# A change to a kernel

A Trainium2 kernel in raw Bass. Each change is traced through the code before it is run; then its result is given, and at the end why.

## The inputs

From the reference program:

~~~python
D_MODEL = 1024
BATCH = 1
SEQ = 512
DEPTH = 1
HEAD_DIM = 64
N_ATTN_HEADS = 8
ATTN_WIDTH = N_ATTN_HEADS * HEAD_DIM
N_SGU_GROUPS = 8
SGU_GROUP_DIM = 64
SGU_WIDTH = N_SGU_GROUPS * SGU_GROUP_DIM
MIX_WIDTH = ATTN_WIDTH + SGU_WIDTH
IN_WIDTH = 3 * ATTN_WIDTH + 2 * SGU_WIDTH
DILATION_PATTERNS = ((128, 1), (512, 4), (2048, 16))
SGU_CHUNK = 128
ROPE_THETA = 500000.0
ROT_DIM = HEAD_DIM // 4
N_GROUPS = 4
EXPERTS_PER_GROUP = 8
TOP_K = 2
EXPERT_FF = 256
LN_EPS = 1e-5
NEG_INF = -1e30
DEEPNORM_ALPHA = (2 * DEPTH) ** 0.25
DEEPNORM_BETA = (8 * DEPTH) ** -0.25
DEPTH_2 = 2
GRID_W = 64
CTX_LEN = 256
N_EVEN = (DEPTH_2 + 1) // 2
N_ODD = DEPTH_2 // 2
EPS = 1e-6
ROPE_BASE = 10000.0
CHUNK = 128
Q_BLOCK = 128
RET_HEADS = 8
RET_DK = 64
RET_DV = 64
RET_WIDTH = RET_HEADS * RET_DV
SSD_HEADS = 8
SSD_HEADDIM = 64
SSD_INNER = SSD_HEADS * SSD_HEADDIM
SSD_GROUPS = 2
SSD_STATE = 128
SSD_CONV = 5
CONV_CH = SSD_INNER + 2 * SSD_GROUPS * SSD_STATE
MLA_HEADS = 16
def setup_inputs(seed=0):
    out = dict(first_inputs(seed))
    for name, value in second_inputs(seed + 1).items():
        if name != "x":
            out[name + "_2"] = value
    return out
def setup_inputs(seed=0):
    import zlib
    import numpy as np
    out = dict(_drawn_inputs(seed))
    spreads = {}
    factors = {'sgu_ln_b': 7.937,
     'b_group': 8.0,
     'b_expert': 8.0,
     'ssd_conv_b_2': 6.224,
     'ssd_d_2': 8.0,
     'ssd_norm_w_2': 8.0,
     'ret_gn_w_2': 8.0,
     'mla_q_norm_w_2': 8.0,
     'mla_kv_norm_w_2': 8.0,
     'final_norm_w_2': 2.79}
    for name, (base, spread) in spreads.items():
        noise = np.random.default_rng([zlib.crc32(name.encode()), seed]).standard_normal(out[name].shape)
        drawn = base * np.exp(spread * noise) if base else spread * noise
        out[name] = jnp.asarray(drawn.astype(out[name].dtype))
    for name, factor in factors.items():
        out[name] = (out[name] * factor).astype(out[name].dtype)
    return out
~~~

## The kernel

This version passes the check below. Parts that the changes do not touch are left out, as marked.

~~~python
import numpy as np
import concourse.bass as bass
from concourse import mybir
P = 128
F32 = mybir.dt.float32
F32R = mybir.dt.float32r
I32 = mybir.dt.int32
U32 = mybir.dt.uint32
NTILE = 24
ALU = mybir.AluOpType
ACT = mybir.ActivationFunctionType
AX = mybir.AxisListType.X
# ... lines 13 to 19 left out
def constants():
# ... lines 21 to 43 left out
    c = ((d >= 0) & (d <= 128)).astype(int) + ((d >= 0) & (d % 4 == 0)) + ((d >= 0) & (d % 16 == 0))
    lnc = np.array([-1e30, 0.0, np.log(2.0), np.log(3.0)], np.float32)[c]
# ... lines 46 to 58 stand in the diff
    xb_copy=("h1_T_copy", 8), cq_copy=("z_copy", 12), cqb_copy=("cq_copy", 4), ck_copy=("g_silu", 12), kp_copy=("conv_silu", 8),
    k_nope=("conv_raw", 16), scaled=("cond", 1),
# ... lines 61 to 66 left out
    pT_dve=("masked", 32), k_rope=("conv", 8), h2=("h1", 4), result=("h2", 4), combined=("logit", 4), selected=("chosen", 1),
    token_ids=("selected", 1), conv_w=("wsp_m", 1), log_a=("conv_w", 1), cums_used=("log_a", 1), neg_cum=("cums_used", 1))
class Lane:
    def __init__(self, e, own):
        self.e, self.own, self.passed, self.raised, self.tally, self.last = e, own, {}, {}, {}, None
    def wait_ge(self, sig, value):
        if value > 0 and sig.base + value > self.passed.get(sig.sem.name, 0):
            self.e.wait_ge(sig.sem, sig.base + value)
            self.passed[sig.sem.name] = sig.base + value
    def settle(self):
        if self.last:
            self.wait_ge(*self.last)
    def up(self, ins, sig):
        sig = sig or self.own
        assert sig.before is None or self.raised[sig.before[0]] == sig.before[1]
        n = self.raised[sig.name] = self.raised.get(sig.name, 0) + 1
        self.last = (sig, n)
        return ins.then_inc(sig.sem, 1)
    def tt(self, dst, a, b, op, inc=None):
        return self.up(self.e.tensor_tensor(dst, a, b, op), inc)
# ... lines 87 to 90 left out
    def stt(self, dst, a, s, b, op0, op1, inc=None):
        return self.up(self.e.scalar_tensor_tensor(dst, a, s, b, op0, op1), inc)
    def red(self, dst, a, op, neg=False, inc=None):
        return self.up(self.e.tensor_reduce(dst, a, AX, op, negate=neg), inc)
    def recip(self, dst, a, inc=None):
        return self.up(self.e.reciprocal(dst, a), inc)
    def copy(self, dst, src, inc=None):
        return self.up(self.e.tensor_copy(dst, src), inc)
    def fn(self, dst, src, f, inc=None, **kw):
        return self.up(self.e.activation(dst, src, f, **kw), inc)
    def cast(self, dst, src, inc=None):
        return self.up(self.e.copy(dst, src), inc)
    def mul(self, dst, src, by, inc=None):
        return self.up(self.e.mul(dst, src, by), inc)
    def acc(self, out, pairs, inc=None):
        for k, (l, r) in enumerate(pairs):
            ins = self.e.matmul(out, l, r, start=k == 0, stop=k == len(pairs) - 1)
        if inc:
            self.up(ins, inc)
    def each(self, outs, inc=None):
        for o, l, r in outs:
            ins = self.e.matmul(o, l, r, start=True, stop=True)
        if inc:
            self.up(ins, inc)
    def turns(self, pairs, ident, inc):
        for o, i_ in pairs:
            ins = self.e.transpose(o, i_, ident[0:i_.shape[0], 0:i_.shape[0]])
        self.up(ins, inc)
class Chain:
    def __init__(self, lane):
        self.lane = lane
    def tt(self, *a, **k):
        self.lane.settle()
        return self.lane.tt(*a, **k)
# ... lines 125 to 130 left out
    def red(self, *a, **k):
        self.lane.settle()
        return self.lane.red(*a, **k)
# ... lines 134 to 136 left out
    def copy(self, *a, **k):
        self.lane.settle()
        return self.lane.copy(*a, **k)
# ... lines 140 to 143 left out
    def __init__(self, name, sem, base, before=None):
        self.name, self.sem, self.base, self.before = name, sem, base, before
# ... lines 146 to 166 left out
def program(nc, A, out):
    S = Sems(nc, FOLLOWS)
# ... lines 169 to 171 left out
    PS = nc.alloc_psum_tensor("PS", [P, 4096], F32)
    def bk(i, n=512, at_=0):
        return PS[:, 512 * i + at_:512 * i + at_ + n]
    H, H_r = at("H", 0, 6144), at("Hr", 0, 6144, F32R)
    con, ada = at("con", 6144, 1436), at("ada", 7584, 192)
    gate, sm = at("gate", 7792, 2048), at("sm", 9840, 292)
# ... lines 178 to 180 left out
    MIX, MIXr = at("MIX", E0 + 6144, 6144), at("MIXr", E0 + 6144, 6144, F32R)
    R, X = at("R", E0 + 12288, 12288), at("X", E0 + 24576, 6144)
# ... lines 183 to 195 left out
    ident, ones, iot = C["ident"], C["ones"], C["iot"]
# ... lines 197 to 205 left out
    def piece(src, freed, hi=None):
        U.append(dict(src=src, k=src.shape[0] // P, n=src.shape[1], freed=freed, hi=hi, hi_free=None, ord=None))
# ... lines 208 to 230 left out
    W0 = A["ret_ssd_w_in_2"][0]
    WQK = len(U)
# ... lines 233 to 239 stand in the diff
        piece(W0[:, a:a + 256], done, hib[n % 2])
# ... lines 241 to 243 left out
    W1 = A["mla_w_in_2"][0]
    wuq, wukv = A["mla_w_uq_2"][0], A["mla_w_ukv_2"][0]
    def ffn_pieces(l):
# ... lines 247 to 258 left out
        for what, gs in st:
# ... lines 260 to 264 left out
            for g in gs:
                hi = wHP[l][(len(U) - FFN[l]) % 3]
                if what == "down":
                    piece(A["w_ffn_down_2"][l][256 * g:256 * g + 256, :], (S(f"down{l}"), n_dn), hi)
                else:
                    w = A["w_ffn_gate_2" if what == "gate" else "w_ffn_up_2"][l]
                    piece(w[:, 256 * g:256 * g + 256], (S(f"gu{l}"), n_gu), hi)
    ffn_pieces(0)
    MLA = len(U)
# ... lines 274 to 280 stand in the diff
        for b in range(3):
            piece(wuq[:, 768 * hf + 256 * b:768 * hf + 256 * b + 256], (S("uq"), 12 * hf + 12))
        piece(wukv[:, 1024 * hf:1024 * hf + 1024], (S("ukv"), 12 * hf + 12))
# ... lines 284 to 287 left out
    for n, u in enumerate(U):
        u["slot"], u["turn"] = n % 4, 16 * (n // 4 + 1)
# ... lines 290 to 298 left out
    def fetch(s, n, *after):
# ... lines 300 to 304 left out
        s.e.dma_start(cut(u, u["raw"]), u["src"].rearrange("(k p) n -> p k n", p=P)).then_inc(S(f"piece{u['slot']}").sem, 16)
    def landed(x, n):
        x.wait_ge(S(f"piece{U[n]['slot']}"), U[n]["turn"])
        return cut(U[n], U[n]["raw"])
# ... lines 309 to 327 left out
        a.fn(dst, src, f, inc=S("val"), **kw)
# ... lines 329 to 354 left out
        c.tt(x, x, b, ALU.add, inc=inc)
# ... lines 356 to 374 left out
    def ada_pe(p, c):
        if c < 24:
# ... lines 377 to 379 left out
            for i in range(2):
                for j in range(4):
                    k = 2 * j + i
                    ins = p.e.matmul(PS[32 * j:32 * j + 32, 512 * b:512 * b + 512], cTv[:, k, :], w[k // 4][:, k % 4, :], start=i == 0, stop=i == 1)
# ... lines 384 to 414 left out
    def begin_sp(s):
# ... lines 416 to 424 left out
        s.wait_ge(S("cond_T"), 1)
# ... lines 426 to 439 left out
    def begin_act(a):
        a.wait_ge(S("in"), 96)
        a.fn(cond, cond, ACT.Silu, inc=S("cond"))
        for k in range(8):
            a.wait_ge(S("x_T"), k + 1)
            a.cast(xH[:, k, :], bk((k + 1) % 8), inc=S("x_high"))
    def begin_dve(v):
        v.wait_ge(S("cond_T"), 1)
# ... lines 448 to 450 left out
        v.copy(bcol, bk(0, 96, 16), inc=S("bcol"))
# ... lines 452 to 477 left out
    qT = R[:, 0:2048].rearrange("p (k t) -> p k t", k=4)
    kT = R[:, 2048:4096].rearrange("p (k t) -> p k t", k=4)
    vt = R[:, 4096:6144].rearrange("p (t d) -> p t d", t=4)
    ut = R[:, 6144:8192].rearrange("p (t d) -> p t d", t=4)
# ... lines 482 to 490 left out
    def proj1_pe(p):
        p.wait_ge(S("x_low"), 8)
        def turn(i):
            p.wait_ge(S("roped1"), i + 1)
            p.wait_ge(S("qkT_copy"), i - 1)
            x = tmp[i % 2][:, 0:256]
            p.turns([(bk(6 + i % 2, 128, 128 * b), x[:, 128 * b:128 * b + 128]) for b in range(2)], ident, S("qk_T"))
# ... lines 498 to 522 left out
    def proj1_act(a):
        high(a, W_IN[0])
        for n in range(10):
# ... lines 526 to 530 left out
            for t in range(4):
# ... lines 532 to 536 left out
                a.wait_ge(S("proj1"), g + 1)
# ... lines 538 to 540 left out
                elif n < 8:
                    i = g - 16
                    a.wait_ge(S("qk_T"), i - 1)
# ... lines 544 to 552 left out
    def turned_act(a, i):
        a.wait_ge(S("qk_T"), i + 1)
# ... lines 555 to 557 left out
    def proj1_dve(v):
# ... lines 559 to 566 left out
        for n in range(10):
# ... lines 568 to 572 left out
            for t in range(4):
# ... lines 574 to 576 left out
                if n < 2:
                    v.wait_ge(S("proj1"), g + 1)
# ... lines 579 to 587 left out
            if n == 8:
                for h in range(2):
                    v.wait_ge(S("wsp_T"), h + 1)
                    v.copy(wspT[:, 4 * h:4 * h + 4, :], bk(6 + h).rearrange("p (g t) -> p g t", g=4), inc=S("wsp_copy"))
# ... lines 592 to 598 stand in the diff
    ADA_AT = range(6, 35, 8)
    def attn1_pe(p):
# ... lines 601 to 603 left out
        p.wait_ge(S("v_copy"), 8)
        p.wait_ge(S("ada_copy"), 16)
# ... lines 606 to 626 stand in the diff
                nk, x = units1[m][1] + 1, xb[m % 3]
                p.wait_ge(S("prob"), m + 1)
                p.wait_ge(S("prob_T_copy"), m - 1)
                p.turns([(bk(3 + m % 2, 128, 128 * b), x[:, 128 * b:128 * b + 128]) for b in range(nk)], ident, S("prob_T"))
# ... lines 631 to 633 left out
    def attn1_dve(v):
        c = 16
        for n in range(35):
            if n < 32:
# ... lines 638 to 640 left out
                v.wait_ge(S("score"), n + 1)
                v.wait_ge(S("prob_T"), n - 2)
# ... lines 643 to 646 left out
            if 1 <= n <= 32:
                w = 128 * units1[n - 1][1] + 128
                x, (m, l) = xb[(n - 1) % 3][:, 0:w], ml(n - 1)
                v.wait_ge(S("exp1"), n)
# ... lines 651 to 656 left out
    def attn1_act(a):
        a.wait_ge(S("gated"), 4)
        c = 16
        for n in range(35):
            if n < 32:
                w = 128 * units1[n][1] + 128
# ... lines 663 to 679 stand in the diff
                c += 1
    lnr = X[:, 1024:5120]
    wr = X[:, 0:288].rearrange("p (k n) -> p k n", k=8)
    br = X[:, 288:324]
    hT = MIX[:, 2048:6144].rearrange("p (k t) -> p k t", k=8)
    lg = X[:, 5120:5264].rearrange("p (t n) -> p t n", t=4)
    def out1_sp(s):
        s.wait_ge(S("masked"), 32)
# ... lines 688 to 692 left out
        for g in range(4):
            s.e.dma_start(wr[:, :, 4 + 8 * g:12 + 8 * g], A["w_expert"][0][g].rearrange("(k p) n -> p k n", p=P)).then_inc(S("in3").sem, 16)
# ... lines 695 to 701 stand in the diff
            p.turns([(bk(3 + k % 3, 128, 128 * t), mix1[:, t, 128 * k:128 * k + 128]) for t in range(4)], ident, S("mix_T"))
        p.wait_ge(S("mix_T_copy"), 4)
        def logits(t):
            p.wait_ge(S("h1"), t + 1)
            for b in range(2):
                p.wait_ge(S("h1_T_copy"), 2 * t + b - 1)
                p.turns([(bk(4 + b, 128, 128 * j), hl[:, t, 128 * (4 * b + j):128 * (4 * b + j) + 128]) for j in range(4)],
                        ident, S("h1_T"))
# ... lines 710 to 737 left out
    def out1_dve(v):
        def logit(t):
            v.wait_ge(S("logit_m"), t + 1)
# ... lines 741 to 781 left out
        p.acc(bk(1, 48), sel, inc=S("row_ids"))
# ... lines 783 to 789 left out
    def route_dve(v):
# ... lines 791 to 808 left out
        es, e1, o1, o2, kk8, e2 = (rt0[:, 96 + 32 * j:128 + 32 * j] for j in range(6))
# ... lines 810 to 825 left out
        c.tt(dd, m2, m1, ALU.subtract, inc=S("arg"))
# ... lines 827 to 831 left out
        v.wait_ge(S("logit_m"), 4)
        c.tt(v4d(A1), ohb, v8(o1).unsqueeze(2).to_broadcast([P, 4, 4, 8]), ALU.mult)
        c.tt(v4d(A2), ohb, v8(o2).unsqueeze(2).to_broadcast([P, 4, 4, 8]), ALU.mult)
        c.tt(AS, A1, A2, ALU.add, inc=S("chosen"))
# ... lines 836 to 891 left out
        v.ts(idx, bk(1, 48), 4096.0, None, ALU.add, inc=S("token_ids"))
# ... lines 893 to 899 stand in the diff
    sil, ab, abT = ([MIX[:, a_ + 256 * j:a_ + 256 * j + 256] for j in range(2)] for a_ in (0, 512, 1024))
    aT = AT[:, :].rearrange("p (k t) -> p k t", k=8)
    hgT = [aT[:, :, 128 * j:128 * j + 128] for j in range(2)]
    hnb0 = [aT[:, :, 256 + 128 * j:384 + 128 * j] for j in range(2)]
    hnb6 = [MIX[:, 2688:3712], MIX[:, 1152:2176]]
    TILES = [x for i in range(8) for x in (2 * i, 2 * i + 1, MORE_AT + i)]
    at_tile = {n: j for j, n in enumerate(TILES)}
    def expert_slot(n, r):
        return XSLOT[6 * (n % 2) + r if n < MORE_AT else 12 + r % 2][0]
    def more_ready(n, third_):
        return S("w_more"), 32 * (3 * (n - MORE_AT) + third_ + 1)
    def expert_piece(s, n, r):
        half = r // 2
        if n < 2:
            s.wait_ge(*XSLOT[6 * n + r][1])
        elif r < 4:
            s.wait_ge(S("up"), at_tile[n - 2] + 1)
# ... lines 917 to 922 left out
    def more_pieces(s, n, third_):
        if third_ == 1:
            s.wait_ge(S("up_half"), n - MORE_AT + 1)
        elif third_ == 2:
            s.wait_ge(S("up"), at_tile[n] + 1)
        elif n > MORE_AT:
            s.wait_ge(S("down"), 2 * at_tile[n - 1] + 2)
        else:
            s.wait_ge(*XSLOT[12][1])
# ... lines 932 to 958 left out
    def experts_pool(g):
# ... lines 960 to 965 left out
        for j in range(NTILE + 5):
            if j < NTILE:
                n = TILES[j]
                g.wait_ge(S("rows_T"), 2 * (j - 2))
# ... lines 970 to 980 left out
    def experts_pe(p):
# ... lines 982 to 988 left out
        def up(j, ks):
            n = TILES[j]
            for k in ks:
                for e in range(2):
                    w = expert_slot(n, 2 * (k // 4) + e).rearrange("p (k n) -> p k n", k=4)
                    ins = p.e.matmul(PS[64 * e:64 * e + 64, 512 * (2 + j % 2):512 * (3 + j % 2)],
                                     hgT[j % 2][:, k, 64 * e:64 * e + 64], w[:, k % 4, :], start=k == 0, stop=k == 7)
            p.up(ins, S("up" if ks[-1] == 7 else "up_half"))
        def down(j):
# ... lines 998 to 1001 left out
            for c in range(2):
                p.wait_ge(S(f"y_copy{c}"), j)
                for f in range(2):
                    for e in range(2):
                        ins = p.e.matmul(PS[64 * e:64 * e + 64, 512 * (5 + c):512 * (6 + c)],
# ... lines 1007 to 1035 left out
    def experts_act(a):
# ... lines 1037 to 1040 left out
        def rows(j):
            a.wait_ge(S("rows_T"), 2 * j + 1)
            a.wait_ge(S("up"), j - 1)
            a.cast(hgT[j % 2][:, 0:4, :], bk(0).rearrange("p (k t) -> p k t", k=4), inc=S("rowsA"))
        rows(0)
        for j in range(NTILE + 1):
            if j < NTILE:
                a.wait_ge(S("up"), j + 1)
# ... lines 1049 to 1063 left out
    def experts_dve(v):
        def rows(j):
            v.wait_ge(S("rows_T"), 2 * j + 2)
            v.wait_ge(S("up"), j - 1)
# ... lines 1068 to 1154 left out
    def qkv_pe(p):
        def project(i):
            w, t = G6[i]
            p.wait_ge(S("proj6_copy"), i - 3)
            p.wait_ge(S("tail_act"), 4 * TAIL_OF[t])
            p.wait_ge(S("tail_dve"), 4 * TAIL_OF[t])
            if w == "v":
                p.wait_ge(S("w_v"), 32)
                ws = [w_v[k // 4][:, k % 4, :] for k in range(8)]
            else:
                w0 = WQK + (2 if w == "k" else 0)
                pair = [landed(p, w0), landed(p, w0 + 1)]
                ws = [pair[k // 4][:, k % 4, :] for k in range(8)]
            p.acc(bk(i % 4), [(aT[:, k, 128 * t:128 * t + 128], ws[k]) for k in range(8)], inc=S("proj6"))
        def turn(i):
            m, x = T6.index(i), src6(i)
            p.wait_ge(*((S("roped6"), R6.index(i) + 1) if i in R6 else (S("proj6_copy"), i + 1)))
            p.wait_ge(S("qk6_copy"), m - 1)
            p.turns([(bk(4 + m % 2, 128, 128 * b), x[:, 128 * b:128 * b + 128]) for b in range(4)], ident, S("qk6_T"))
# ... lines 1174 to 1181 left out
        project(3)
        turn(2)
        project(4)
        tail(2)
        project(5)
        turn(3)
        tail(3)
        for i in range(6, 10):
# ... lines 1190 to 1210 stand in the diff
        def copy(i):
            w, t = G6[i]
            a.wait_ge(S("proj6"), i + 1)
            if i == 0:
                a.wait_ge(S("down"), 2 * NTILE)
                a.wait_ge(S("normed_T"), 4)
            if w == "q":
                m = [j for j in T6 if G6[j][0] == "q" and G6[j][1] % 2 == t % 2 and j < i]
                if m:
                    a.wait_ge(S("qk6_T"), T6.index(m[-1]) + 1)
                a.cast(qtmp[t % 2], bk(i % 4), inc=S("proj6_copy"))
            elif w == "k":
                a.mul(rk[:, t, :], bk(i % 4), 0.125, inc=S("proj6_copy"))
            else:
                if t < 4:
                    a.wait_ge(S("combined"), 4)
                a.cast(rv[:, t, :], bk(i % 4), inc=S("proj6_copy"))
        def turned(i):
# ... lines 1229 to 1231 left out
            a.wait_ge(S("qk6_T"), m + 1)
# ... lines 1233 to 1262 left out
        for i in range(10, 14):
            copy(i)
# ... lines 1265 to 1268 left out
        for i in range(14, 18):
# ... lines 1270 to 1276 stand in the diff
            v.wait_ge(S("scaled"), 4)
# ... lines 1278 to 1283 left out
            head_dve(v, t, hnb6[t % 2])
        for t in range(4):
            one(t)
            tail_dve(v, 6, aT[:, :, 128 * t:128 * t + 128], 0, 0, 1, t)
        for i in range(10, 14):
            roped(v, i)
# ... lines 1290 to 1299 stand in the diff
    gnw, snw = X[:, 3072:3584], X[:, 3584:4096]
    def qkv_sp(s):
        for n in range(2):
            fetch(s, WQK + n, (S("down"), 2 * at_tile[15] + 2))
        for b in range(2):
            s.e.dma_start(w_v[b], W0[512 * b:512 * b + 512, 1024:1536].rearrange("(k p) n -> p k n", p=P)).then_inc(S("w_v").sem, 16)
        for n in range(2, 4):
            fetch(s, WQK + n, (S("down"), 2 * NTILE))
    def qkv_pool(g):
        for t in range(4):
            if t == 0:
# ... lines 1311 to 1316 stand in the diff
        g.wait_ge(S("h2"), 4)
        for dst, src in ((dl, row(A["ret_decay_logit_2"][0].rearrange("a h -> (a h)"), 16)),
                         (dtb, row(A["ssd_dt_bias_2"][0].rearrange("a h -> (a h)"), 16)),
                         (alog, row(A["ssd_a_log_2"][0].rearrange("a h -> (a h)"), 16)),
                         (dsk, row(A["ssd_d_2"][0], 8)), (cw[0:5, :], A["ssd_conv_w_2"][0]),
# ... lines 1322 to 1327 stand in the diff
    td = X[:, 2048:2176]
# ... lines 1329 to 1333 left out
        c.tt(u, x, u, ALU.min, inc=S("arg"))
        ask(v)
        c.ts(w, u, 1.0, None, ALU.add, inc=S("arg"))
# ... lines 1337 to 1346 left out
    def softplus_act(a, u, w, lw):
        answer(a, u, u, ACT.Exp)
        answer(a, lw, w, ACT.Ln)
    def decay_dve(v):
        v.wait_ge(S("params"), 128)
# ... lines 1352 to 1358 left out
        c.tt(WW, ET, CU, ALU.subtract, inc=S("arg"))
        ask(v)
        c.ts(sA, la, -1.0, None, ALU.mult)
        v.wait_ge(S("proj6"), 10)
        for h in range(8):
# ... lines 1364 to 1375 stand in the diff
        a.wait_ge(S("arg"), n + 1)
        a.fn(WW, WW, ACT.Exp)
# ... lines 1378 to 1384 stand in the diff
    Eb = X[:, 1024:2048].rearrange("p (h i) -> p h i", h=8)
# ... lines 1386 to 1481 left out
    def ret_pe(p):
# ... lines 1483 to 1490 left out
        p.wait_ge(S("proj6_copy"), 18)
        scan_pe(p, "_r", 0, rval, lambda t: [(128 * q, 128, rqT[:, q, 128 * t:128 * t + 128]) for q in range(4)],
                lambda t: [(128 * q, 128, rk[:, t, 128 * q:128 * q + 128]) for q in range(4)], prep, lambda i: None)
    def ret_act(a):
        def side(i):
            if i == 0:
                high(a, RET)
# ... lines 1498 to 1504 stand in the diff
        a.wait_ge(S("conv_w"), 1)
        scan_act(a, "_r", 0, lambda i: None, side)
    def ret_dve(v):
        def mixed(i):
            wv = Wb[i % 2].rearrange("p (h i) -> p h i", h=8)
            pair = lambda a_, j: a_.rearrange("p (g j) i -> p g j i", j=2)[:, :, j, :]
# ... lines 1511 to 1522 left out
        v.wait_ge(S("proj6_copy"), 18)
        v.wait_ge(S("qk6_T"), 12)
# ... lines 1525 to 1529 left out
    def gnorm_pe(p):
        p.wait_ge(S("a_low"), 8)
        p.wait_ge(S("conv_w"), 1)
# ... lines 1533 to 1537 left out
    def gnorm_act(a):
        answer(a, v48, v48, ACT.Sqrt)
        for n in range(2):
            high(a, RET + n + 1)
            for t in range(6):
                a.wait_ge(S("gproj"), 6 * n + t + 1)
                if n == 0 and t == 0:
                    a.wait_ge(S("kv_r"), 10)
                a.fn(sg[:, t, 256 * n:256 * n + 256], bk(4 + (6 * n + t) % 4, 256), ACT.Silu, inc=S("g_silu"))
    def gnorm_dve(v):
        v.wait_ge(S("kv_r"), 10)
# ... lines 1549 to 1585 left out
    def conv_pe(p):
# ... lines 1587 to 1589 left out
        p.wait_ge(S("y_copy_r"), 6)
        def turn(b):
            p.wait_ge(S("conv_silu"), b + 1)
            for j, (t0, nt) in enumerate(((0, 4), (4, 2))):
                p.wait_ge(S("xb_copy"), 2 * (b - 1) + j + 1)
                p.turns([(bk(4 + j, 128, 128 * q), CSRC(b)[:, 128 * (t0 + q):128 * (t0 + q) + 128]) for q in range(nt)],
                        ident, S("xb_T"))
# ... lines 1597 to 1610 left out
    def conv_act(a):
        a.wait_ge(S("params"), 128)
        a.fn(ea, alog, ACT.Exp, inc=S("exp_a"))
# ... lines 1614 to 1751 left out
    def ssd_pool(g):
# ... lines 1753 to 1762 left out
        g.wait_ge(S("kv_s"), 10)
# ... lines 1764 to 1790 left out
    def mix_pe(p):
        p.wait_ge(S("gated_r"), 6)
        p.wait_ge(S("y_copy_s"), 6)
# ... lines 1794 to 1796 left out
        def turn(k, j):
            t0, nt = ((0, 4), (4, 2))[j]
            i = 2 * k + j
            p.wait_ge(S("mixed_T_copy"), i - 3)
            p.turns([(bk(i % 4, 128, 128 * q), mx[:, t0 + q, 128 * k:128 * k + 128]) for q in range(nt)], ident, S("mixed_T"))
# ... lines 1802 to 1809 left out
    def mix_act(a):
        def turned(k, j):
            t0, nt = ((0, 4), (4, 2))[j]
# ... lines 1813 to 1859 left out
    def ffn_pe(p, l, oT_, first_w, end):
# ... lines 1861 to 1875 left out
        for m_, (what, gs, first) in enumerate(STEPS[l]):
            if m_ == 2:
                gates_pe(p, l, 5, l == 0, TMPS[l], (7,))
            if what != "down":
                g = gs[0]
                wh, wl = parts(p, first)
                for f in range(2):
                    fs = slice(128 * f, 128 * f + 128)
                    for j, (t0, ln) in enumerate(segs):
# ... lines 1885 to 1891 left out
                        if m_ == 0:
                            p.wait_ge(S(f"a_low{l}"), (t0 + ln) // 128)
# ... lines 1894 to 2036 left out
    hn1 = [R[:, 1024 * j:1024 * j + 1024] for j in range(3)]
    aT1 = AT1[:, :].rearrange("p (k t) -> p k t", k=8)
# ... lines 2039 to 2044 stand in the diff
    ckT = X[:, 3072:4608].rearrange("p (k t) -> p k t", k=2)
# ... lines 2046 to 2072 left out
    def query_act(a, t):
        if t < 4:
            a.wait_ge(S("cq_a"), t + 1)
# ... lines 2076 to 2083 left out
    def latent_pe(p):
# ... lines 2085 to 2090 left out
        def turn_q(t):
            for h, (k0, m) in enumerate(((0, 4), (4, 2))):
                p.wait_ge(S("cq_norm"), t + 1)
                p.wait_ge(S("cqT_copy"), 2 * (t - 1) + h + 1)
                p.turns([(bk(h, 128, 128 * j), cq[:, t, 128 * (k0 + j):128 * (k0 + j) + 128]) for j in range(m)], ident, S("cq_T"))
        def turn_k(i):
            t = CK[i]
            p.wait_ge(S("ck_norm"), i + 1)
            p.wait_ge(S("ckT_copy"), i - 1)
            p.turns([(bk(5 + i % 2, 128, 128 * j), ck[:, t, 128 * j:128 * j + 128]) for j in range(2)], ident, S("ck_T"))
        p.wait_ge(S("tail_dve"), 72)
        p.wait_ge(S("tail_act"), 72)
        for t in range(4):
            p.wait_ge(S("cq_copy"), 4)
            p.wait_ge(S("cqb_copy"), t - 1)
            p.acc(bk(2 + t % 2, 256), [(aT1[:, k, 128 * t:128 * t + 128], w[:, k, :]) for k in range(8)], inc=S("cq_b"))
            if t:
                turn_q(t - 1)
        w = landed(p, MLA + 3)
        for i, t in enumerate(CK):
            p.wait_ge(*((S("ck_copy"), i - 1) if i > 1 else (S("cqb_copy"), i + 3)))
            p.acc(bk(2 + i % 2, 256), [(aT1[:, k, 128 * t:128 * t + 128], w[:, k, :]) for k in range(8)], inc=S("ckv"))
            if i == 0:
                turn_q(3)
# ... lines 2115 to 2125 stand in the diff
        def head(x, n, r):
            a.settle()
            a.fn(junk[:, 0:n], x, ACT.Square, inc=S("square"), accum_out=r)
            answer(a, r, r, ACT.Sqrt)
        a.wait_ge(S("down0"), 72)
        for t in range(4):
            a.wait_ge(S("cq_b"), t + 1)
            a.cast(cq[:, t, 512:768], bk(2 + t % 2, 256), inc=S("cqb_copy"))
            head(cq[:, t, :], 768, rr2[:, t:t + 1])
        for i, t in enumerate(CK):
# ... lines 2136 to 2144 stand in the diff
        v.wait_ge(S("norm_w_T"), 1)
        v.copy(nw[:, 0:6], bk(4, 6))
        v.copy(nw[:, 6:8], bk(4, 2, 8))
# ... lines 2148 to 2171 left out
        for i, t in enumerate(CK):
            head(ck[:, t, :], 256, rr2[:, 4 + t:5 + t], S("ck_norm"))
            if i == 0:
                turned_q(3)
            else:
# ... lines 2177 to 2183 stand in the diff
        g.wait_ge(S("ac_low0"), 11)
        g.e.dma_start(nrm[0:6, 0:128], A["mla_q_norm_w_2"][0].rearrange("(k p) -> k p", p=P)).then_inc(S("norm_w").sem, 16)
# ... lines 2186 to 2189 left out
    qTm = R[0:96, 0:4096].rearrange("p (h t) -> p h t", h=8)
    kTm = R[0:96, 4096:10240].rearrange("p (h t) -> p h t", h=8)
    vm = AT1[:, 0:3072].rearrange("p (t d) -> p t d", t=6)
    qx = [R[:, 10240:11008], R[:, 11008:11776]]
    pb = [AT1[:, 3072:3840], AT1[:, 3840:4608], R[:, 10240:11008]]
    pTm = [Z[:, 4608:6144].rearrange("p (b q) -> p b q", b=3) for Z in (AT1, X)]
    oT = MIX1[:, 0:4096].rearrange("p (k t) -> p k t", k=8)
    SC = 96.0 ** -0.5
    units2 = [(h, t) for h in range(8) for t in range(4)]
    QK2 = [("q", t) for t in range(4)] + [("k", t) for t in range(6)]
# ... lines 2200 to 2209 stand in the diff
        def turn(i):
            what, t = QK2[i]
            n = 20 * hf + 2 * i
            x = qx[t % 2]
            if what == "q":
                p.wait_ge(S("q_rope"), 4 * hf + t + 1)
            else:
                p.wait_ge(S("k_nope"), 12 * hf + 2 * t + 2)
                p.wait_ge(S("k_rope"), 6 * hf + t + 1)
            for b in range(2):
                p.wait_ge(S("qk2_act"), n // 2)
                p.wait_ge(S("qk2_dve"), n // 2)
                p.turns([(PS[0:96, 512 * (6 + b) + 128 * j:512 * (6 + b) + 128 * j + 128],
                          x[:, 96 * (4 * b + j):96 * (4 * b + j) + 96]) for j in range(4)], ident, S("qk2_T"))
# ... lines 2224 to 2243 left out
        for n in range(35):
            if n < 32:
                h, t = units2[n]
                q = 32 * hf + n
                p.wait_ge(S("exp2"), q - 1)
                b = 2 * (n % 2)
                p.each([(bk(b), qTm[:, h, 128 * t:128 * t + 128], kTm[:, h, 0:512]),
# ... lines 2251 to 2262 stand in the diff
                p.wait_ge(S("prob2"), q + 1)
                for g in range(2):
                    p.wait_ge(S("pT_act" if g == 0 else "pT_dve"), q)
                    p.turns([(bk(4 + g, 128, 128 * b), x[:, 384 * g + 128 * b:384 * g + 128 * b + 128]) for b in range(3)], ident, S("p2_T"))
    def heads_act(a, hf):
        def turned(i):
# ... lines 2269 to 2271 left out
            a.wait_ge(S("qk2_T"), n + 1)
            a.cast(dT[:, 0:4, 128 * t:128 * t + 128], PS[0:96, 512 * 6:512 * 7].rearrange("p (h t) -> p h t", h=4), inc=S("qk2_act"))
        a.wait_ge(S("p2_T"), 64 * hf)
        for t in range(4):
            a.wait_ge(S("qk2_T"), 20 * hf + 2 * (t - 1) if t > 1 else 0)
# ... lines 2277 to 2282 left out
        for t in range(6):
            xk = qx[t % 2].rearrange("p (h d) -> p h d", h=8)
            a.wait_ge(S("qk2_T"), 20 * hf + 2 * (3 + t - 1))
# ... lines 2286 to 2291 left out
        for n in range(35):
            if n < 32:
# ... lines 2294 to 2297 left out
                a.wait_ge(S("p2_T"), 2 * (q - 2))
                a.fn(x, PS[:, 512 * b:512 * b + 768], ACT.Exp, inc=S("exp2"), bias=m, accum_out=l)
            if n >= 3 and units2[n - 3][1] == 3:
# ... lines 2301 to 2307 stand in the diff
                a.wait_ge(S("p2_T"), 2 * q + 1)
                a.wait_ge(S("o2"), 8 * hf + units2[n - 2][0])
                a.cast(pTm[0][:, :, 128 * t:128 * t + 128], bk(4, 384).rearrange("p (b q) -> p b q", b=3), inc=S("pT_act"))
    def heads_dve(v, hf):
        def turned(i):
# ... lines 2313 to 2315 left out
            v.wait_ge(S("qk2_T"), n + 2)
            v.copy(dT[:, 4:8, 128 * t:128 * t + 128], PS[0:96, 512 * 7:512 * 8].rearrange("p (h t) -> p h t", h=4), inc=S("qk2_dve"))
        for t in range(4):
            v.wait_ge(S("uq_copy"), 12 * hf + 3 * t + 3)
# ... lines 2320 to 2326 stand in the diff
                g = 2 * t + b
                v.wait_ge(S("k_nope"), 12 * hf + g + 1)
                v.copy(vm[:, t, 256 * b:256 * b + 256].rearrange("p (h d) -> p h d", h=4),
                       bk(3 + g % 3).rearrange("p (h d) -> p h d", h=4)[:, :, 64:128], inc=S("v_take"))
            v.settle()
            v.copy(xk[:, :, 64:96], kp[:, t, :].unsqueeze(1).to_broadcast([P, 8, 32]), inc=S("k_rope"))
            turned(3 + t)
        turned(9)
        for n in range(35):
            if n < 32:
                q = 32 * hf + n
                b = 2 * (n % 2)
                v.wait_ge(S("score2"), q + 1)
                v.wait_ge(S("exp2"), q - 7)
                v.red(ml(n)[0], PS[:, 512 * b:512 * b + 768], ALU.max, neg=True, inc=S("top2"))
            if 1 <= n <= 32:
                q = 32 * hf + n - 1
                x, (m, l) = pb[(n - 1) % 3], ml(n - 1)
                v.wait_ge(S("exp2"), q + 1)
# ... lines 2346 to 2348 left out
            if 2 <= n < 34:
                q = 32 * hf + n - 2
                t = units2[n - 2][1]
                v.wait_ge(S("p2_T"), 2 * q + 2)
                v.wait_ge(S("o2"), 8 * hf + units2[n - 2][0])
# ... lines 2354 to 2372 left out
    def tensor(e):
# ... lines 2374 to 2387 left out
        ffn_pe(p, 0, aT, RWO, next_pe)
# ... lines 2389 to 2395 stand in the diff
        a = Lane(e, S("own_act"))
# ... lines 2397 to 2495 left out
~~~

## The check

Each version is built for the chip and then run in the instruction-level simulator with its race detector on. The run must end, and the outputs must be finite and agree with the reference within bounds. A version can fail by a data race, a semaphore race, a deadlock, NaN or inf, wrong values, a read of memory that it has not written, or a refusal by the build. The simulator fills memory that was never written with NaN and refuses most reads of bytes that still belong to an earlier tile.

## Change 1, to the kernel above

~~~diff
--- before.py
+++ after.py
@@ -46,13 +46,13 @@
     lnc = lnc.reshape(4, P, S_).transpose(1, 0, 2).reshape(P, 4 * S_)
     return np.ascontiguousarray(pack), np.ascontiguousarray(lnc)
 FOLLOWS = dict(
-    score2=("score", 32), o2=("o", 8), p2_T=("prob_T", 32), qk6_T=("qk_T", 16), qk2_T=("qk6_T", 12), kv_s=("kv_r", 10),
+    score2=("score", 32), o2=("o", 4), p2_T=("prob_T", 32), qk6_T=("qk_T", 16), qk2_T=("qk6_T", 12), kv_s=("kv_r", 10),
     y_s=("y_r", 6), inter_s=("inter_r", 10), sc_s=("raw_r", 12), outp0=("out1", 8), outp1=("outp0", 12), gu0=("up", 24),
     gu1=("gu0", 88), down0=("down", 48), down1=("down0", 72), mixed_T=("mix_T", 4), conv_in=("gproj", 12), zproj=("conv_in", 16),
     uq=("cq_b", 4), ukv=("ckv", 6), xb_T=("h1_T", 8), cq_T=("xb_T", 12), ck_T=("wsp_T", 3), gate_m05=("gate_m02", 4),
     gate_m12=("gate_m05", 4), gate_m15=("gate_m12", 2), cum_s=("spatial", 4), row_ids=("ranks", 1), cums=("row_ids", 1),
-    conv_w_T=("cond_T", 1), norm_w_T=("conv_w_T", 1), cq_a=("dt_raw", 6), kpe=("logit_m", 4), rows_T=("x_T", 8), proj6=("proj1", 40),
-    y_copy_s=("y_copy_r", 6), exp2=("exp1", 32), o2_copy=("o_copy", 8), pT_act=("prob_T_copy", 32), gate05=("gate02", 4),
+    conv_w_T=("cond_T", 1), norm_w_T=("conv_w_T", 1), cq_a=("dt_raw", 2), kpe=("logit_m", 4), rows_T=("x_T", 8), proj6=("proj1", 40),
+    y_copy_s=("y_copy_r", 6), exp2=("exp1", 32), o2_copy=("o_copy", 4), pT_act=("prob_T_copy", 32), gate05=("gate02", 4),
     gate12=("gate05", 4), gate15=("gate12", 2), a_high=("x_high", 8), a_high0=("a_high", 8), a_high1=("a_high0", 6),
     gu_silu0=("silu", 24), gu_silu1=("gu_silu0", 44), ac_high0=("rowsA", 24), ac_high1=("ac_high0", 11), qk6_copy=("qkT_copy", 16),
     qk2_act=("qk6_copy", 12), proj6_copy=("act1", 32), uq_copy=("proj6_copy", 18), mixed_T_copy=("mix_T_copy", 4),
@@ -233,7 +233,7 @@
     pieces512(W0[:, 0:512], lambda c: (S("proj6"), 14))
     pieces512(W0[:, 512:1024], lambda c: (S("proj6"), 18))
     DT = len(U)
-    piece(W0[:, 3584:3600], (S("dt_raw"), 6))
+    piece(W0[:, 3584:3600], (S("dt_w"), 1))
     RET = len(U)
     for n, a in enumerate((1536, 1792, *range(2560, 3584, 256), 2048, 2304)):
         done = (S("gproj"), 6 * n + 6) if n < 2 else (S("conv_in"), 4 * n - 4) if n < 6 else (S("zproj"), 6 * n - 30)
@@ -274,7 +274,7 @@
     pieces512(W1[:, 0:512], lambda c: (S("cq_a"), 4))
     piece(W1[:, 512:768], (S("cq_b"), 4))
     piece(W1[:, 768:1024], (S("ckv"), 6))
-    piece(W1[:, 1024:1056], (S("kpe"), 6))
+    piece(W1[:, 1024:1056], (S("kpe"), 2))
     UQ = []
     for hf in range(2):
         UQ.append(len(U))
@@ -592,7 +592,8 @@
                 v.wait_ge(S("wsp_T"), 3)
                 v.copy(bsp, bk(6, 8), inc=S("wsp_copy"))
         gated(3)
-    units1 = [(h, t) for h in range(8) for t in range(4)]
+    units1 = [(2 * hp + e, t) for hp in range(4) for t in range(4) for e in range(2)]
+    probT = [ut, MIX[:, 2048:4096].rearrange("p (t d) -> p t d", t=4)]
     xb = tmp[0:3]
     mT = AT[:, 0:4096].rearrange("p (k t) -> p k t", k=8)
     ml = lambda n: (sm[:, 2 * (n % 8):2 * (n % 8) + 1], sm[:, 2 * (n % 8) + 1:2 * (n % 8) + 2])
@@ -606,21 +607,22 @@
         p.wait_ge(S("ada_add"), 15)
         c = 16
         for n in range(35):
-            if n < 32:
-                h, t = units1[n]
-                r0 = 64 * (h % 2)
-                p.wait_ge(S("masked"), n - 2)
-                p.each([(bk(n % 3, 128 * t + 128), qT[r0:r0 + 64, h // 2, 128 * t:128 * t + 128],
-                         kT[r0:r0 + 64, h // 2, 0:128 * t + 128])], inc=S("score"))
-            if n >= 3 and units1[n - 3][1] == 3:
-                h = units1[n - 3][0]
-                r0 = 64 * (h % 2)
+            if n < 32 and n % 2 == 0:
+                for m in (n, n + 1):
+                    h, t = units1[m]
+                    r0 = 64 * (h % 2)
+                    p.wait_ge(S("masked"), m - 2)
+                    p.each([(bk(m % 3, 128 * t + 128), qT[r0:r0 + 64, h // 2, 128 * t:128 * t + 128],
+                             kT[r0:r0 + 64, h // 2, 0:128 * t + 128])], inc=S("score"))
+            if n >= 3 and units1[n - 3][1] == 3 and units1[n - 3][0] % 2:
+                hp = units1[n - 3][0] // 2
                 p.wait_ge(S("prob_T_copy"), n - 2)
-                p.wait_ge(S("o_copy"), h)
-                po = PS[r0:r0 + 64, 512 * 5:512 * 6]
+                p.wait_ge(S("o_copy"), hp)
                 for b in range(4):
-                    ins = p.e.matmul(po[:, 128 * b:512], vt[:, b, 64 * h:64 * h + 64], ut[:, b, 128 * b:512],
-                                     start=b == 0, stop=b == 3)
+                    for e in range(2):
+                        h = 2 * hp + e
+                        ins = p.e.matmul(PS[64 * e:64 * e + 64, 512 * 5 + 128 * b:512 * 6], vt[:, b, 64 * h:64 * h + 64],
+                                         probT[e][:, b, 128 * b:512], start=b == 0, stop=b == 3)
                 p.up(ins, S("o"))
             if 2 <= n < 34:
                 m = n - 2
@@ -663,17 +665,16 @@
                 x, (m, l) = xb[n % 3], ml(n)
                 a.wait_ge(S("top"), n + 1)
                 a.fn(x[:, 0:w], x[:, 0:w], ACT.Exp, inc=S("exp1"), bias=m, accum_out=l)
-            if n >= 3 and units1[n - 3][1] == 3:
-                h = units1[n - 3][0]
-                r0 = 64 * (h % 2)
-                a.wait_ge(S("o"), h + 1)
-                a.cast(mT[r0:r0 + 64, h // 2, :], PS[r0:r0 + 64, 512 * 5:512 * 6], inc=S("o_copy"))
+            if n >= 3 and units1[n - 3][1] == 3 and units1[n - 3][0] % 2:
+                hp = units1[n - 3][0] // 2
+                a.wait_ge(S("o"), hp + 1)
+                a.cast(mT[:, hp, :], bk(5), inc=S("o_copy"))
             if 2 <= n < 34:
                 m = n - 2
                 h, t = units1[m]
                 a.wait_ge(S("prob_T"), m + 1)
-                a.wait_ge(S("o"), h)
-                a.cast(ut[:, 0:t + 1, 128 * t:128 * t + 128], bk(3 + m % 2, 128 * t + 128).rearrange("p (b q) -> p b q", b=t + 1),
+                a.wait_ge(S("o"), h // 2)
+                a.cast(probT[h % 2][:, 0:t + 1, 128 * t:128 * t + 128], bk(3 + m % 2, 128 * t + 128).rearrange("p (b q) -> p b q", b=t + 1),
                        inc=S("prob_T_copy"))
             if n in ADA_AT:
                 ada_act(a, c)
@@ -695,7 +696,7 @@
         s.e.dma_start(br[:, 0:4], row(A["b_group"][0], 4)).then_inc(S("in3").sem, 16)
         s.e.dma_start(br[:, 4:36], row(A["b_expert"][0].rearrange("g e -> (g e)"), 32)).then_inc(S("in3").sem, 16)
     def out1_pe(p):
-        p.wait_ge(S("o_copy"), 8)
+        p.wait_ge(S("o_copy"), 4)
         p.wait_ge(S("prob_T_copy"), 32)
         for k in range(4):
             p.wait_ge(S("mix_T_copy"), k - 2)
@@ -893,7 +894,7 @@
     third = [gate[:, :], X[:, 1024:3072]]
     XSLOT = [(HIw[:, 0:2048], (S("proj1"), 40)), (HIw[:, 2048:4096], (S("proj1"), 40)), (gate[:, :], (S("ada_row"), 16)),
              (R[:, 8192:10240], (S("spatial"), 4))]
-    XSLOT += [(R[:, a_:a_ + 2048], (S("o"), 8)) for a_ in (0, 2048, 4096, 6144, 10240)]
+    XSLOT += [(R[:, a_:a_ + 2048], (S("o"), 4)) for a_ in (0, 2048, 4096, 6144, 10240)]
     XSLOT += [(X[:, 1024:3072], (S("h1"), 4))] + [(ring[:, a_:a_ + 2048], (S("ada_row"), 24)) for a_ in (4096, 6144, 0, 2048)]
     hg = [MIX[:, 4096:5120], MIX[:, 5120:6144], X[:, 0:1024]]
     yo = [MIX[:, 2048:3072], MIX[:, 3072:4096]]
@@ -1190,21 +1191,24 @@
             project(i)
             if i == 6:
                 turn(5)
-        for i in range(10, 14):
+        for i in range(10, 18):
             project(i)
             if i > 10:
                 turn(i - 1)
-        w = landed(p, DT)
-        p.wait_ge(S("proj6_copy"), 14)
-        for t in range(6):
-            p.acc(bk(6 + t % 2, 16, 16 * (t // 2)), [(aT[:, k, 128 * t:128 * t + 128], w[:, k, :]) for k in range(8)], inc=S("dt_raw"))
-        p.wait_ge(S("params"), 128)
-        p.turns([(bk(7, 6, 256 + 6 * b), cw[:, 128 * b:128 * b + 128]) for b in range(8)], ident, S("conv_w_T"))
-        turn(13)
-        for i in range(14, 18):
-            project(i)
-            if i > 14:
-                turn(i - 1)
+            if i == 14:
+                p.wait_ge(S("dt_w"), 1)
+                for b, (t0, ln) in ((6, (0, 512)), (7, (512, 256))):
+                    for r in range(2):
+                        for j in range(4):
+                            ins = p.e.matmul(PS[32 * j:32 * j + 32, 512 * b:512 * b + ln], dtw[:, 2 * j + r, :], aT[:, 2 * j + r, t0:t0 + ln],
+                                             start=r == 0, stop=r == 1)
+                    p.up(ins, S("dt_raw"))
+            if i == 15:
+                p.wait_ge(S("params"), 128)
+                p.wait_ge(S("dt_copy"), 2)
+                p.wait_ge(S("sel32"), 1)
+                p.each([(bk(6, 16, 16 * t), dts[:, 128 * t:128 * t + 128], sel32[:, 0:16]) for t in range(6)], S("dt_sel"))
+                p.turns([(bk(6, 6, 256 + 6 * b), cw[:, 128 * b:128 * b + 128]) for b in range(8)], ident, S("conv_w_T"))
         turn(17)
     TAIL_OF = {4: 1, 5: 2, 0: 3, 1: 4, 2: 5, 3: 6}
     def qkv_act(a):
@@ -1270,7 +1274,12 @@
             copy(i)
             if i > 14:
                 turned(i - 1)
+            if i == 15:
+                for b, (t0, ln) in ((6, (0, 512)), (7, (512, 256))):
+                    a.wait_ge(S("dt_raw"), b - 5)
+                    a.cast(dts[:, t0:t0 + ln], bk(b, ln), inc=S("dt_copy"))
         turned(17)
+        softplus_act(a, X[:, 5632:5728], X[:, 5728:5824], sm[:, 32:128])
     def qkv_dve(v):
         def one(t):
             ca, cb = cmb[2 * (t % 2):2 * (t % 2) + 2]
@@ -1290,10 +1299,15 @@
         decay_dve(v)
         for i in range(14, 18):
             roped(v, i)
+        v.red(sel32, ident.rearrange("p (j n) -> p n j", n=32), ALU.add, inc=S("sel32"))
+        dt_dve(v)
     def roped(v, i):
         w, t = G6[i]
         v.wait_ge(S("proj6_copy"), i + 1)
         rope(v, src6(i), 8, 64, 0, 32, cR[:, t, :], sR[:, t, :], u5, v5, S("roped6"))
+    dtw = MIX[:, 3712:3968].rearrange("p (k n) -> p k n", k=8)
+    dts = X[:, 2176:2944]
+    sel32 = sm[:, 224:256]
     pr = X[:, 4096:4160]
     dl, dtb, alog, dsk = pr[:, 0:16], pr[:, 16:32], pr[:, 32:48], pr[:, 48:56]
     cw = MIX[0:6, 0:1024]
@@ -1311,6 +1325,7 @@
                 g.wait_ge(S("y_kept0"), 16 * 12)
                 g.wait_ge(S("y_kept1"), 16 * 12)
                 g.wait_ge(S("down"), 2 * NTILE)
+                g.up(g.e.memset(MIX[:, 3712:3968], 0.0), None)
             g.wait_ge(S("combined"), t - 1)
             for s_ in range(2):
                 g.e.dma_start(cmb[2 * (t % 2) + s_], yd[S_ * s_ + 128 * t:S_ * s_ + 128 * t + 128, :]).then_inc(S(f"gathered{t}").sem, 16)
@@ -1322,6 +1337,8 @@
                          (cw[5:6, :], A["ssd_conv_b_2"][0].rearrange("(a n) -> a n", a=1)),
                          (gnw, row(A["ret_gn_w_2"][0], 512)), (snw, row(A["ssd_norm_w_2"][0], 512))):
             g.e.dma_start(dst, src).then_inc(S("params").sem, 16)
+        g.settle()
+        g.copy(dtw[:, :, 0:16], landed(g, DT), inc=S("dt_w"))
     la, sA, sB = X[:, 4160:4176], X[:, 4176:4192], X[:, 4192:4208]
     CU, WW, ET = X[:, 4208:4224], X[:, 4224:4240], X[:, 4240:4256]
     Dr = X[:, 1024:2048].rearrange("p (h i) -> p h i", h=8)
@@ -1364,12 +1381,12 @@
             c.ts(td, C["dm"], la[:, h:h + 1], None, ALU.mult)
             c.stt(Dr[:, h, :], C["dm"], sA[:, 8 + h:9 + h], td, ALU.mult, ALU.min, inc=S("arg") if h == 7 else None)
         ask(v)
-        for t in range(6):
-            v.wait_ge(S("dt_raw"), t + 1)
-            v.tt(dt[:, t, :], bk(6 + t % 2, 16, 16 * (t // 2)), dtb, ALU.add, inc=S("dt_sum"))
+    def dt_dve(v):
+        v.wait_ge(S("dt_sel"), 1)
+        v.tt(dt, bk(6, 96).rearrange("p (t n) -> p t n", t=6), dtb.unsqueeze(1).to_broadcast([P, 6, 16]), ALU.add)
         softplus_dve(v, fl(dt), 96, X[:, 5632:5728], X[:, 5728:5824], sm[:, 32:128], sm[:, 128:224])
         v.wait_ge(S("conv_w_T"), 1)
-        v.copy(X[:, 4256:4304], bk(7, 48, 256), inc=S("conv_w"))
+        v.copy(X[:, 4256:4304], bk(6, 48, 256), inc=S("conv_w"))
     def decay_act(a):
         softplus_act(a, sA, sB, sm[:, 0:16])
         n = count(a, "val")
@@ -1378,7 +1395,6 @@
         a.fn(ET, ET, ACT.Exp)
         a.fn(CU, CU, ACT.Exp, inc=S("val"))
         answer(a, X[:, 1024:2048], X[:, 1024:2048], ACT.Exp)
-        softplus_act(a, X[:, 5632:5728], X[:, 5728:5824], sm[:, 32:128])
     mx = MIX[:, :].rearrange("p (t d) -> p t d", t=6)
     vh = lambda a: a.rearrange("p (h d) -> p h d", h=8)
     Wb = [X[:, 2048:3072], X[:, 0:1024]]
@@ -1498,7 +1514,7 @@
             elif i <= 8:
                 if i == 1:
                     a.wait_ge(S("h2_kept"), 64)
-                    a.wait_ge(S("dt_raw"), 6)
+                    a.wait_ge(S("dt_raw"), 2)
                     a.wait_ge(S("proj6"), 18)
                 a.cast(aH[:, i - 1, :], aT[:, i - 1, :], inc=S("a_high"))
         a.wait_ge(S("params"), 128)
@@ -2039,6 +2055,7 @@
     cq = R[:, 3072:6144].rearrange("p (t d) -> p t d", t=4)
     nrm = MIX1[:, 4800:6144]
     nw, rr2, junk = nrm[:, 256:264], nrm[:, 264:284], nrm[:, 284:1052]
+    kps = junk
     ck = MIX1[:, 3072:4608].rearrange("p (t d) -> p t d", t=6)
     kp = MIX1[:, 4608:4800].rearrange("p (t d) -> p t d", t=6)
     cqT = X[:, 0:3072].rearrange("p (k t) -> p k t", k=6)
@@ -2115,11 +2132,17 @@
             else:
                 turn_k(i - 1)
         w = landed(p, MLA + 4)
-        for t in range(6):
-            p.wait_ge(*((S("kp_copy"), t - 1) if t > 1 else (S("ck_copy"), t + 5)))
-            p.acc(bk(2 + t % 2, 32), [(aT1[:, k, 128 * t:128 * t + 128], w[:, k, :]) for k in range(8)], inc=S("kpe"))
-            if t == 0:
-                turn_k(5)
+        p.wait_ge(S("ck_copy"), 6)
+        for b, (t0, ln) in ((2, (0, 512)), (3, (512, 256))):
+            for r in range(2):
+                for j in range(4):
+                    ins = p.e.matmul(PS[32 * j:32 * j + 32, 512 * b:512 * b + ln], w[:, 2 * j + r, :], aT1[:, 2 * j + r, t0:t0 + ln],
+                                     start=r == 0, stop=r == 1)
+            p.up(ins, S("kpe"))
+        turn_k(5)
+        p.wait_ge(S("kp_raw"), 2)
+        p.wait_ge(S("cqT_copy"), 8)
+        p.each([(bk(4, 32, 32 * t), kps[:, 128 * t:128 * t + 128], sel32) for t in range(6)], S("kp_sel"))
     CK = [4, 5, 0, 1, 2, 3]
     def latent_act(a):
         tail_act(a, 1, aT1[:, :, 640:768], 1, 0, 1, 5)
@@ -2136,9 +2159,12 @@
             a.wait_ge(S("ckv"), i + 1)
             a.cast(ck[:, t, :], bk(2 + i % 2, 256), inc=S("ck_copy"))
             head(ck[:, t, :], 256, rr2[:, 4 + t:5 + t])
-        for t in range(6):
-            a.wait_ge(S("kpe"), t + 1)
-            a.cast(kp[:, t, :], bk(2 + t % 2, 32), inc=S("kp_copy"))
+        for b, (t0, ln) in ((2, (0, 512)), (3, (512, 256))):
+            a.wait_ge(S("kpe"), b - 1)
+            a.settle()
+            a.cast(kps[:, t0:t0 + ln], bk(b, ln), inc=S("kp_raw"))
+        a.wait_ge(S("kp_sel"), 1)
+        a.cast(kp, bk(4, 192).rearrange("p (t d) -> p t d", t=6), inc=S("kp_copy"))
         gates_act(a, 1, 2, False, (7,))
     def latent_dve(v):
         tail_dve(v, 0, aT1[:, :, 640:768], 1, 0, 1, 5)
@@ -2177,7 +2203,7 @@
                 turned_k(i - 1)
         turned_k(5)
         for t in range(4):
-            v.wait_ge(S("kp_copy"), t + 1)
+            v.wait_ge(S("kp_copy"), 1)
             rope(v, kp[:, t, :], 1, 32, 0, 16, cM[:, t, :], sM[:, t, :], uM, vM, S("kp_rope"))
     def latent_pool(g):
         g.wait_ge(S("down0"), 72)
@@ -2200,10 +2226,10 @@
     def heads_pe(p, hf):
         if hf == 0:
             gates_pe(p, 1, 2, False, GS1, (7,))
-            p.wait_ge(S("kp_copy"), 6)
+            p.wait_ge(S("kp_copy"), 1)
             p.wait_ge(S("cqT_copy"), 8)
         p.wait_ge(S("ckT_copy"), 6)
-        p.wait_ge(S("o2_copy"), 8 * hf)
+        p.wait_ge(S("o2_copy"), 16 * hf)
         p.wait_ge(S("exp2"), 32 * hf)
         p.wait_ge(S("pT_act"), 32 * hf)
         p.wait_ge(S("pT_dve"), 32 * hf)
@@ -2251,12 +2277,14 @@
                         (bk(b + 1, 256), qTm[:, h, 128 * t:128 * t + 128], kTm[:, h, 512:768])], inc=S("score2"))
             if n >= 3 and units2[n - 3][1] == 3:
                 h = units2[n - 3][0]
-                r0 = 64 * (h % 2)
                 p.wait_ge(S("pT_act"), 32 * hf + n - 2)
                 p.wait_ge(S("pT_dve"), 32 * hf + n - 2)
-                p.wait_ge(S("o2_copy"), 8 * hf + h)
-                p.acc(PS[r0:r0 + 64, 512 * 6:512 * 7], [(vm[:, b, 64 * h:64 * h + 64], pTm[b // 3][:, b % 3, :]) for b in range(6)],
-                      inc=S("o2"))
+                p.wait_ge(S("o2_copy"), 2 * (8 * hf + h))
+                for b in range(6):
+                    for e in range(2):
+                        ins = p.e.matmul(PS[64 * e:64 * e + 64, 512 * 6:512 * 6 + 256], vm[:, b, 64 * h:64 * h + 64],
+                                         pTm[b // 3][:, b % 3, 256 * e:256 * e + 256], start=b == 0, stop=b == 5)
+                p.up(ins, S("o2"))
             if 2 <= n < 34:
                 q = 32 * hf + n - 2
                 x = pb[(n - 2) % 3]
@@ -2301,7 +2329,8 @@
                 h = units2[n - 3][0]
                 r0, hh = 64 * (h % 2), 8 * hf + h
                 a.wait_ge(S("o2"), hh + 1)
-                a.cast(oT[r0:r0 + 64, hh // 2, :], PS[r0:r0 + 64, 512 * 6:512 * 7], inc=S("o2_copy"))
+                for e in range(2):
+                    a.cast(oT[r0:r0 + 64, hh // 2, 256 * e:256 * e + 256], PS[64 * e:64 * e + 64, 512 * 6:512 * 6 + 256], inc=S("o2_copy"))
             if 2 <= n < 34:
                 q = 32 * hf + n - 2
                 t = units2[n - 2][1]
@@ -2320,7 +2349,7 @@
             rope(v, qx[t % 2], 8, 96, 64, 16, cM[:, t, :], sM[:, t, :], uM, vM, S("q_rope"))
             if t:
                 turned(t - 1)
-        v.wait_ge(S("kp_copy"), 6)
+        v.wait_ge(S("kp_copy"), 1)
         for t in range(6):
             xk = qx[t % 2].rearrange("p (h d) -> p h d", h=8)
             for b in range(2):
@@ -2389,7 +2418,7 @@
         latent_pe(p)
         heads_pe(p, 0)
         heads_pe(p, 1)
-        p.wait_ge(S("o2_copy"), 16)
+        p.wait_ge(S("o2_copy"), 32)
         p.wait_ge(S("exp2"), 64)
         ffn_pe(p, 1, oT, MWO, nothing)
     def scalar(e):
~~~

### Trace

1. Hunks in order.
- FOLLOWS: `o2` and `o2_copy` follow 4; `cq_a` follows `dt_raw` 2.
- DT piece freed by `dt_w` 1; the 1024:1056 piece freed by `kpe` 2.
- attn1: `units1` pairs heads; new `probT` (`ut` and MIX 2048:4096); score issues in pairs; `o` covers two heads in bank 5; `o_copy` totals 4.
- out1 and XSLOT: `o_copy` 4, `o` 4.
- qkv_pe: loop 10..17 merged; dt in banks 6 and 7 as four 32-column strips; then a selection matmul and the `conv_w_T` turns in bank 6.
- qkv_act: `dts` casts at i 15, and the second softplus after `turned(17)`.
- qkv_dve: `sel32` reduce and `dt_dve` after the last ropes.
- New `dtw` (MIX 3712:3968), `dts` (X 2176:2944), `sel32` (sm 224:256); Pool memset and copy.
- decay: dt part moved out. ret_act: `dt_raw` 2.
- latent: `kpe` in strips, `kps`, `kp_raw`, `kp_sel`, one `kp_copy`.
- heads: `o2` split over two column halves, `o2_copy` twice per head.

2. attn1 order. Unit n is head pair n // 8, t = (n % 8) // 2, e = n % 2. The condition `units1[n - 3][1] == 3 and units1[n - 3][0] % 2` holds at n-3 = 7, 15, 23, 31, so n = 10, 18, 26, 34: four `o` raises, matching the base of 4.

3. Can the paired scores stall? At n=0, m=0 and 1 wait for nothing. At n=2, m=3 waits `masked` 1. At n=16, m=17 waits `masked` 15, which is unit 14. The vector engine masks unit 14 after `prob_T` 12, raised in PE trip 13. At n=30, m=31 waits 29 and unit 28 needs `prob_T` 26, raised in trip 27. No cycle here. Bank m % 3 is protected by `masked` m-2, meaning unit m-3 has been read.

4. Pair product. At n=10 PE waits `prob_T_copy` 8 and `o_copy` 0; ACT made copy 8 in its trip 9. ACT at n=10 waits `o` 1, casts bank 5, then overwrites `probT[0]` for unit 8 under `o` ≥ 4//2... correction: unit 8 is head 2, so the wait is `o` ≥ 1. The old contents have been consumed. Read columns `128 * b:512` of block b are written by t = b..3, so nothing unwritten is used. The two e groups lie on partitions 0-63 and 64-127. The Trainium skill's PSUM page says `has_written` clearing works per bank and quadrant, so the two starts do not clear each other. Earlier users of MIX 2048:4096 are in unshown lines.

5. Pool chain for dt. `g.up(g.e.memset(MIX[:, 3712:3968], 0.0), None)` at t == 0, after both `y_kept` waits and `down` 48. `g.settle()` orders the copy behind it, since no other raise lies between. The copy fills columns 0:16 of each 32, and columns 16:32 are zero. `hnb6[0]` ends at 3712, so it does not touch `dtw`. GpSimd reads and writes SBUF only, which is legal.

6. Selection algebra. Strip j sums k = 2j and 2j+1 into partitions 32j..32j+31. `sel32[p, n]` sums `ident[p, 32j + n]` over j, so it is 1 where p % 32 == n. The product `dts.T @ sel32[:, 0:16]` gives the full sum. Values are right if the order can be reached.

7. Who raises `sel32`, and when? PE, in trip i == 15, after `project(15)` and `turn(14)`:
`p.wait_ge(S("dt_copy"), 2)` and `p.wait_ge(S("sel32"), 1)`.
The next loop trip, with `project(16)`, is behind this wait on the same queue. `dt_copy`: ACT at i 15 does `copy(15)` (`proj6` 16, issued), `turned(14)` (issued before the block), then casts on `dt_raw` 1 and 2, both raised in trip 14. That wait is met.
`sel32` is raised only by the vector line `v.red(sel32, ..., inc=S("sel32"))`, placed after `for i in range(14, 18): roped(v, i)`.

8. Can the vector engine reach that line? `roped` opens with `v.wait_ge(S("proj6_copy"), i + 1)`. For i = 14 it needs 15, and for i = 15 it needs 16; both are supplied by ACT copies 14 and 15. For i = 16 it needs 17. The seventeenth copy is ACT's `copy(16)`, which waits `a.wait_ge(S("proj6"), 17)`. `proj6` 17 comes from `project(16)`. PE has issued projects 0..15 only, so `proj6` is 16, and it is blocked on `sel32`.
The ring is: PE waits `sel32`; vector waits `proj6_copy` 17; ACT waits `proj6` 17; PE.

9. Could a guard open the ring? `Lane.wait_ge` skips only a value of zero or less, or one already passed. This is the first `sel32` wait, with value 1, and any base would only raise it. The wait in `roped` stands before `rope` and depends on nothing from `w`. In ACT, `copy(16)` is in the 14..17 loop after the i == 15 casts, and `proj6_copy` is raised once per copy, so 16 have occurred. The old PE code had no wait on a vector instruction placed after `roped(17)` here: its dt block waited `proj6_copy` 14, weights and `params`. Nothing shown breaks the ring, and timing has no part in it.

10. Remaining places, briefly. Removing `proj6_copy` 14 before the dt matmuls: banks 6 and 7 are not `project` banks (i % 4) or turn banks (4, 5), and tail readers were waited through `tail_act` and `tail_dve`. `dts` is overwritten by `Wb[0]` only after `qk6_T` 12, which PE raises after the selection. In latent, `kps` is `junk`; `a.settle()` waits for the last raise on ACT. `kp_copy` is a single raise and all shown waits read 1. In heads, `o2_copy` is 2 per head, 16 per half, 32 at the end, and the waits match. Each of the two `o2` outputs is 256 columns in bank 6 on its own partition half. Other users of sm 224:256 and the total of semaphores are in unshown lines.

11. Weighing. The attention, expert and latent counts close on the printed lines. The cycle of steps 7 and 8 is certain on every schedule and comes in the qkv phase. Earlier new accesses, chiefly `probT[1]` in MIX, show no conflict in the printed lines. The forecast is a deadlock: PE on `sel32`, vector on `proj6_copy` 17, ACT on `proj6` 17.

Verdict before the run: it deadlocks (chance of passing: 3 in 100).

### Result

The version deadlocked.

~~~text
DeadlockException: Deadlock detected!
simulate(): machine quiescent with 48 timeline(s) still parked — deadlock:
  core 0 I-12591: parked on SemWait { wait: SyncWait { sync_type: semaphore, id: 100, ant_name: Some("s_proj1"), wait_mode: sem_ge_imm, wait_value: Some(57), wait_reg: None }, receive_overhead_ns: 8 }
  core 0 I-15538: parked on SemWait { wait: SyncWait { sync_type: semaphore, id: 128, ant_name: Some("s_act1"), wait_mode: sem_ge_imm, wait_value: Some(49), wait_reg: None }, receive_overhead_ns: 11 }
  core 0 I-18815: parked on SemWait { wait: SyncWait { sync_type: semaphore, id: 132, ant_name: Some("s_wsp_m"), wait_mode: sem_ge_imm, wait_value: Some(5), wait_reg: None }, receive_overhead_ns: 8 }
  core 0 I-19984: parked on SemWait { wait: SyncWait { sync_type: semaphore, id: 100, ant_name: Some("s_proj1"), wait_mode: sem_ge_imm, wait_value: Some(58), wait_reg: None }, receive_overhead_ns: 0 }
[cut]
~~~

## Trying a fix

Steps 7 and 8 found it: `s_proj1` 57 is base 40 plus `proj6` 17 and `s_act1` 49 is base 32 plus `proj6_copy` 17, with the tensor queue held at `sel32`. The message is cut there. The reduce must precede the ropes that need later projections.

~~~diff
--- before.py
+++ after.py
@@ -1298,7 +1298,7 @@
             roped(v, i)
         decay_dve(v)
+        v.red(sel32, ident.rearrange("p (j n) -> p n j", n=32), ALU.add, inc=S("sel32"))
         for i in range(14, 18):
             roped(v, i)
-        v.red(sel32, ident.rearrange("p (j n) -> p n j", n=32), ALU.add, inc=S("sel32"))
         dt_dve(v)
     def roped(v, i):
~~~

The reduce reads only `ident` and now follows `decay_dve`, whose shown wait is `proj6` 10, so `sel32` rises without `project(16)`. `dt_dve` stays behind the ropes, and its inputs come from PE trip 15. No count changes. The risks are unshown users of `sm` 224:256, of the `dts` range, or of bank 6 before `dt_dve` reads it, and later phases that the deadlock hid. A pass is more likely than not. Chance of passing: 72 in 100.

The patched version passed the check.

The run confirms that the deadlock is gone and shows no race on `sm` 224:256, `dts` or bank 6; the patched version was not run on a chip. The patch cures the fault and gives up no part of the change: only the `sel32` reduce moved. The forecast's "whose shown wait is `proj6` 10" is incomplete, since `decay_dve` also shows `v.wait_ge(S("params"), 128)`.

## Why change 1 failed

Each engine takes its own instructions in order, so a wait is never met if its raise needs something that stands behind that wait. This follows from the in-order queues in the code. Before the change, the tensor queue waited in its dt block for nothing that the vector engine raises after its last ropes. A chip would hang as well (not run): the hang page of the Trainium skill lists unsatisfiable semaphore waits as a cause.

The trace in hindsight. The forecast was right. Steps 7 and 8 decided it, and step 9's claim that no guard opens the ring is borne out. Step 4 on the earlier users of MIX 2048:4096, and step 10 on the tail readers of banks 6 and 7 and on the readers of `dts`, rest partly on left-out lines. The patched version keeps those accesses and passed, which settles them for the simulator only. The trace named no second fault, and the run of the patched version showed none.

To carry over. When a change adds a wait, find the raise that brings the semaphore to the awaited count. Check that neither that raise nor any wait ahead of it on its own queue depends, directly or through other engines, on an instruction that stands behind the new wait.
